# A change to a kernel

A Trainium2 kernel in Tile. Each change is traced through the code before it is run; then its result is given, and at the end why.

## The inputs

From the reference program:

~~~python
D_MODEL = 1024
BATCH = 1
SEQ = 512
DEPTH = 2
N_EVEN = (DEPTH + 1) // 2
N_ODD = DEPTH // 2
Q_BLOCK = 128
RMS_EPS = 1e-6
NEG_INF = -1e30
FOX_HEADS = 8
FOX_HEAD_DIM = 64
FOX_WIDTH = FOX_HEADS * FOX_HEAD_DIM
FORGET_BIAS_MEAN = 3.0
MLA_HEADS = 8
MLA_NOPE_DIM = 64
MLA_ROPE_DIM = 32
MLA_V_DIM = 64
MLA_Q_RANK = 384
MLA_KV_RANK = 256
ROPE_THETA = 10000.0
EVEN_IN_WIDTH = 3 * FOX_WIDTH + FOX_HEADS + MLA_Q_RANK + MLA_KV_RANK + MLA_ROPE_DIM
EVEN_MIX_WIDTH = FOX_WIDTH + MLA_HEADS * MLA_V_DIM
DIFF_HEADS = 8
DIFF_HEAD_DIM = 64
DIFF_V_DIM = 2 * DIFF_HEAD_DIM
ODD_IN_WIDTH = 4 * DIFF_HEADS * DIFF_HEAD_DIM + DIFF_HEADS * DIFF_V_DIM
ODD_MIX_WIDTH = DIFF_HEADS * DIFF_V_DIM
D_FF = 2816
CONV_WIDTH = 3
DEPTH_2 = 1
N_MIXERS = 2
DN_HEAD_DIM = 128
DN_HEADS = D_MODEL // DN_HEAD_DIM
DN_WIDTH = DN_HEADS * DN_HEAD_DIM
DN_CONV = 4
DN_CHUNK = 64
DN_IN = 4 * DN_WIDTH + 2 * DN_HEADS
SWA_HEAD_DIM = 64
SWA_HEADS = D_MODEL // SWA_HEAD_DIM
WINDOW = 128
def setup_inputs(seed=0):
    out = dict(first_inputs(seed))
    for name, value in second_inputs(seed + 1).items():
        if name != "x":
            out[name + "_2"] = value
    return out
def setup_inputs(seed=0):
    import zlib
    import numpy as np
    out = dict(_drawn_inputs(seed))
    spreads = {}
    factors = {'odd_lambda_k1': 2.72,
     'ffn_conv_b': 3.096,
     'norm_mix_2': 6.371,
     'norm_mlp_2': 18.443,
     'norm_final_2': 8.071,
     'dn_norm_w_2': 23.086}
    for name, (base, spread) in spreads.items():
        noise = np.random.default_rng([zlib.crc32(name.encode()), seed]).standard_normal(out[name].shape)
        drawn = base * np.exp(spread * noise) if base else spread * noise
        out[name] = jnp.asarray(drawn.astype(out[name].dtype))
    for name, factor in factors.items():
        out[name] = (out[name] * factor).astype(out[name].dtype)
    return out
~~~

## The kernel

This version passes the check below. Parts that the changes do not touch are left out, as marked.

~~~python
import math
from contextlib import ExitStack, contextmanager
from functools import partial
import numpy as np
import concourse.bass as bass
import concourse.tile as tile
from concourse import mybir
F32 = mybir.dt.float32
F32R = mybir.dt.float32r
BF16 = mybir.dt.bfloat16
U8 = mybir.dt.uint8
AF = mybir.ActivationFunctionType
ALU = mybir.AluOpType
AX = mybir.AxisListType
PSUM = bass.MemoryType.PSUM
S = 512
D = 1024
P = 128
NT = S // P
KC = D // P
EPS = 1e-6
NEG = -1e30
# ... lines 23 to 28 stand in the diff
EF = 2, 1, 2, 2, 1, 2, 2, 2, 2
EF0 = 3, 1, 1, 2, 1, 2, 2, 2, 2
LAMBDA_INIT = 0.8 - 0.6 * math.exp(-0.3 * 1)
class Out:
    def __init__(self, K, act, nk, wsrc):
        self.K, self.act, self.nk, self.wsrc = K, act, nk, wsrc
        self.banks, self.ws, self.done = {}, {}, set()
    def bank(self, h, t):
        pair = h, t // 2
        if pair not in self.banks:
            self.banks[pair] = [self.K.ps("abcd"[2 * h + t // 2], "o") for _ in range(2)]
        return self.banks[pair][t % 2]
    def weight(self, k, eng=None):
        if k not in self.ws:
            self.ws[k] = self.K.wtile(self.wsrc(k), eng=eng)
        return self.ws[k]
    def mm(self, k, t, h):
        if (k, t, h) in self.done:
            return
        self.done.add((k, t, h))
# ... lines 49 to 54 stand in the diff
    def __init__(self, nc, tc, a, ctx):
        self.nc, self.tc, self.a = nc, tc, a
        pool = lambda name, **kw: ctx.enter_context(tc.tile_pool(name=name, bufs=1, **kw))
        self.const = pool("const")
        self.hp = pool("hp")
        self.wp = pool("wp")
        self.small = pool("small")
        self.psum = pool("psum", space=PSUM)
        self.ident = self.const.tile([P, P], F32, name="ident")
        nc.gpsimd.dma_start(self.ident, a["cst_ident"])
        self.eps = self.const.tile([P, 1], F32, name="eps")
        nc.vector.memset(self.eps, EPS)
        self.one = self.const.tile([P, 1], F32, name="one")
        nc.vector.memset(self.one, 1.0)
        self.mhalf = self.const.tile([P, 1], F32, name="mhalf")
        nc.vector.memset(self.mhalf, -0.5)
        self.dram = pool("dram", space=bass.MemoryType.DRAM)
        self.open_x()
        ctx.callback(self.close_x)
        self.lnexp()
        self.hT = None
    def open_x(self):
        self.xp = self.tc.alloc_tile_pool(name="xp", bufs=1, side="right", reuse_waits="tile")
        self.sp = self.xp
        self.x = self.xp.tile([P, NT, D], F32, name="x")
    def close_x(self):
        self.xp.release()
    def spill_x(self):
        self.xd = self.dram.tile([P, NT * D], F32, name="xd")
        self.nc.sync.dma_start(self.xd, self.x.rearrange("p t d -> p (t d)"))
        self.close_x()
    def reload_x(self):
        self.open_x()
        for t in range(NT):
            self.nc.sync.dma_start(self.x[:, t, :], self.xd[:, t * D:(t + 1) * D])
    def pool(self, name, **kw):
        return self.tc.tile_pool(name=name, bufs=1, reuse_waits="tile", **kw)
    def pad(self, pool, nbytes):
        pool.tile([P, nbytes // 4], F32, name=f"pad{nbytes}")
    def ps(self, tag, name="ps"):
        return self.psum.tile([P, 512], F32, tag=tag, name=name, bufs=2)
    def scr(self, name="scr"):
        return self.sp.tile([P, D], F32, tag="scr", name=name, bufs=3)
    def halves(self, name):
        scr = self.scr(name)
        return scr[:, 0:512], scr[:, 512:]
    def junk(self):
        return self.sp.tile([P, D], BF16, tag="junk", name="junk")
# ... lines 103 to 107 left out
    def sm(self, shape, name, bufs=2):
        return self.small.tile(shape, F32, tag=name, name=name, bufs=bufs)
    def gain(self, row, n=D):
        g = self.sp.tile([P, D], F32, tag="gain", name="gain", bufs=2)
        self.nc.sync.dma_start(g[:, :n], row.partition_broadcast(P))
        return g
    def split(self, hi, lo, src, eng=None):
        i = self.nc.scalar.copy(hi, src)
        return i.ins, (eng or self.nc.vector).tensor_tensor(lo, src, hi.bitcast(F32), ALU.subtract).ins
    def wload(self, src, n=1024):
        raw = self.wp.tile([P, 1024], F32, tag="raw", name="raw", bufs=2)
        self.nc.sync.dma_start(raw[:, :n], src)
        return raw
    def wtile(self, src, n=1024, eng=None):
        return self.wsplit(self.wload(src, n), n, eng)
    def wsplit(self, raw, n=1024, eng=None):
        parts, lo = self.wsteps(raw, n, eng)
        lo()
        return parts
    def wsteps(self, raw, n=1024, eng=None):
        hi = self.wp.tile([P, 1024], F32R, tag="whi", name="whi", bufs=4)
        lo = self.wp.tile([P, 1024], F32R, tag="wlo", name="wlo", bufs=4)
        self.nc.scalar.copy(hi[:, :n], raw[:, :n])
        return (hi, lo), lambda: (eng or self.nc.vector).tensor_tensor(lo[:, :n], raw[:, :n], hi.bitcast(F32)[:, :n], ALU.subtract)
    def mm3(self, out, lhs, rhs, start, stop, **kw):
        mm = self.nc.tensor.matmul
        mm(out, lhs[0], rhs[0], start=start, stop=False, **kw)
        mm(out, lhs[0], rhs[1], start=False, stop=False, **kw)
        return mm(out, lhs[1], rhs[0], start=False, stop=stop, **kw)
    def lnexp(self):
        self.tc.keep_in_program_order(self.nc.scalar.preload_act_table_set("natural_log_exp_and_others"))
    def rstd(self, ss, n, name="rstd"):
        nc = self.nc
        w = int(ss.shape[1])
        u = self.sm([P, w], name + "u")
        r = self.sm([P, w], name + "r")
        nc.vector.tensor_scalar(u, ss, 1.0 / n, EPS, ALU.mult, ALU.add)
        nc.gpsimd.tensor_tensor(r, u, self.mhalf.to_broadcast([P, w]), ALU.pow)
        return r
    def new_hT(self):
        hi = self.hp.tile([P, KC, S], F32R, tag="hhi", name="hhi")
        lo = self.hp.tile([P, KC, S], F32R, tag="hlo", name="hlo")
        self.hT = (hi, lo)
    def scale(self, t):
        ss = self.sm([P, 1], "pn_ss")
        self.nc.scalar.activation(self.junk(), self.x[:, t, :], AF.Square, accum_out=ss)
        return self.rstd(ss, D, "pn_r")
    def prenorm(self, i):
        nc = self.nc
        self.new_hT()
        hi, lo = self.hT
        gain = self.gain(self.a["g_pre"][i])
        st = {}
        def scale(t):
            st[t] = self.scale(t)
        def mul(t):
            scr = self.scr("nrm")
            nc.vector.scalar_tensor_tensor(scr, self.x[:, t, :], st[t], gain, ALU.mult, ALU.mult)
            st[t] = scr
        def turn(t):
            scr = st[t]
            st[t] = [self.ps(("ac" if t < 2 else "bd")[half], "pn_t") for half in range(2)]
            for c in range(KC):
                j = c % 4
                nc.tensor.transpose(st[t][c // 4][:, j * P:(j + 1) * P], scr[:, c * P:(c + 1) * P], self.ident)
        def parts(t):
            for half in range(2):
                view = st[t][half].rearrange("p (j q) -> p j q", j=4)
                sl = (slice(None), slice(half * 4, half * 4 + 4), slice(t * P, (t + 1) * P))
                self.split(hi[sl], lo[sl], view)
        return scale, mul, turn, parts
    def postnorm_add(self, gain_row):
        nc = self.nc
        gain = self.gain(gain_row)
        st = {}
        def scale(t, ps):
            sq = self.junk()
            ss = self.sm([P, 2], "po_ss")
            for h in range(2):
                nc.scalar.activation(sq[:, h * 512:(h + 1) * 512], ps[h], AF.Square, accum_out=ss[:, h:h + 1])
            sum_ = self.sm([P, 1], "po_st")
            nc.vector.tensor_tensor(sum_, ss[:, 0:1], ss[:, 1:2], ALU.add)
            st[t] = self.rstd(sum_, D, "po_r"), self.scr("post")
        def mul(t, ps):
            scr = st[t][1]
            for h in range(2):
                c = slice(h * 512, (h + 1) * 512)
                nc.vector.tensor_tensor(scr[:, c], ps[h], gain[:, c], ALU.mult)
        def add(t, ps):
            r, scr = st[t]
            nc.vector.scalar_tensor_tensor(self.x[:, t, :], scr, r, self.x[:, t, :], ALU.mult, ALU.add)
        return scale, mul, add
    def plain_add(self):
        def nothing(t, ps):
            pass
        def add(t, ps):
            for h in range(2):
                c = slice(h * 512, (h + 1) * 512)
                self.nc.vector.tensor_tensor(self.x[:, t, c], ps[h], self.x[:, t, c], ALU.add)
        return nothing, nothing, add
    def proj_A(self, ps, w, M, nk, rhs, cols=slice(0, S), woff=0):
        for k in range(nk):
            self.step_A(ps, w, M, nk, rhs, k, cols, woff)
    def step_A(self, ps, w, M, nk, rhs, k, cols, woff=0):
        sl = slice(woff + k * M, woff + (k + 1) * M)
        self.mm3(ps[:M, cols], (w[0][:, sl], w[1][:, sl]), (rhs[0][:, k, cols], rhs[1][:, k, cols]),
                 k == 0, k == nk - 1)
    def proj_B(self, ps, t, ws, kper, N, lhs, ks=None, nk=KC):
# ... lines 216 to 221 left out
    def proj_out(self, out, finish, nxt=None, tail=4):
# ... lines 223 to 236 left out
        order = [(k, h) for k in range(body, nk) for h in range(2)]
        def block(t, i0=0, i1=2 * tail):
            for k, h in order[i0:i1]:
                out.mm(k, t, h)
        banks = lambda t: (out.bank(0, t), out.bank(1, t))
# ... lines 242 to 252 left out
        i, (srcs, run) = nxt
        f_scale, f_mul, f_add = (lambda t, f=f: f(t, banks(t)) for f in finish)
        E = mybir.EngineType
        scale, mul, turn, parts = self.prenorm(i)
        ws2 = []
        def weight(eng=None):
            if len(ws2) < len(srcs):
                ws2.append(self.wtile(*srcs[len(ws2)], eng=eng))
        with self.tc.manual_schedule(engines={E.PE, E.Activation, E.DVE}):
# ... lines 262 to 295 left out
            steps = run(ws2)
# ... lines 297 to 305 left out
    def transpose_P(self, PT, Pt, qb, name, copy=None):
# ... lines 307 to 312 left out
        src = pt[:, :n * P].rearrange("p (k q) -> p k q", k=n)
        copy = copy or (nc.vector.tensor_copy if qb % 2 else nc.scalar.copy)
        copy(dst, src)
    def head_pair(self, pp, score, v, vcol):
        nc = self.nc
        mm = nc.tensor.matmul
        PTs = [pp.tile([P, NT, S], F32, tag="PT", name="PT", bufs=2) for _ in range(2)]
        st = {}
# ... lines 321 to 339 left out
        def turn(qb, j):
            self.transpose_P(PTs[j], st[qb, j][0], qb, "ptr", nc.scalar.copy)
        po = []
        def pv():
# ... lines 344 to 360 left out
                mla = wo.tile([P, 4, S], F32R, name="mhi"), wo.tile([P, 4, S], F32R, name="mlo")
# ... lines 362 to 365 left out
    def _even_attention(self, pp, fox, oT, out):
        nc, a = self.nc, self.a
        hT = self.hT
        mm = nc.tensor.matmul
# ... lines 370 to 398 left out
        ps = self.ps("c", "kr")
# ... lines 400 to 405 left out
        nc.scalar.activation(e, e, AF.Exp, scale=-1.0)
        nc.scalar.activation(e, e, AF.Ln, bias=self.one[G, :])
# ... lines 408 to 427 left out
        E = mybir.EngineType
        rr = [(slice(64 * j, 64 * j + 64), slice(64 - 64 * j, 128 - 64 * j)) for j in range(2)]
        ws, w_lo = {}, {}
        def w_hi(name, src, n=1024, eng=None):
            ws[name], w_lo[name] = self.wsteps(self.wload(src, n), n, eng)
        def weight(name, src, n=1024, eng=None):
            w_hi(name, src, n, eng)
            w_lo[name]()
        def fox_project(i):
# ... lines 437 to 439 left out
            steps = [(1, lambda n=n, k=k, ps=ps: self.step_A(ps, ws[n, i], P, KC, hT, k, slice(0, S)))
# ... lines 441 to 461 left out
        def compress(c0, n, name, nw, cost):
            W = n * P
            kper = KC // nw
            steps = []
            turns = []
            def block(t):
                st = {}
                def step(k):
                    if k == 0:
                        st["ps"] = self.ps("c", "c")
                    self.proj_B(st["ps"], t, [ws[name, i] for i in range(nw)], kper, W, hT, [k])
                def stat():
                    ss = self.sm([P, 1], "c_ss")
                    nc.scalar.activation(self.junk()[:, 0:W], st["ps"][:, 0:W], AF.Square, accum_out=ss)
                    st["r"] = self.rstd(ss, W, "c_r")
                def norm():
                    st["c"] = self.scr("c")
                    nc.vector.scalar_tensor_tensor(st["c"][:, 0:W], st["ps"][:, 0:W], st["r"], gq[:, c0 * P:c0 * P + W], ALU.mult, ALU.mult)
                def turn():
                    st["pt"] = pt = self.ps("b", "ct")
                    for j in range(n):
                        nc.tensor.transpose(pt[:, j * P:(j + 1) * P], st["c"][:, j * P:(j + 1) * P], self.ident)
                def put():
                    sl = (slice(None), slice(c0, c0 + n), slice(t * P, (t + 1) * P))
                    self.split(cT[0][sl], cT[1][sl], st["pt"][:, :W].rearrange("p (j q) -> p j q", j=n))
                return [(cost, partial(step, k)) for k in range(KC)], stat, norm, turn, put
            return [block(t) for t in range(NT)]
        def flat(blocks, late=None):
            steps, rest = [], list(late or [])
# ... lines 491 to 509 left out
        class Head2:
            def __init__(h, i):
                h.i = i
                h.q, h.k = queries[i % 2], keys[i % 2]
                h.pq = {}
# ... lines 515 to 541 left out
        for c, step in steps:
# ... lines 543 to 545 left out
        for step in splits[1:]:
            step()
        pv_ = out_ = nothing
        with self.tc.manual_schedule(engines={E.PE, E.Activation, E.DVE}):
            for i in range(4):
                scores, divide, turn, pv, po = self.head_pair(pp, score, fv, 128 * i)
# ... lines 552 to 633 left out
        steps, late = flat(compress(0, 3, "cq", 4, 0.75), late[3:])
        for c, step in steps:
# ... lines 636 to 653 left out
        nxt = Head2(1)
# ... lines 655 to 657 left out
        with self.tc.manual_schedule(engines={E.PE, E.Activation, E.DVE}):
            for i in range(4):
                scores, divide, turn, pv, po = self.head_pair(pp, h.score, mv, 128 * i)
# ... lines 661 to 715 left out
                h, nxt = nxt, then
# ... lines 717 to 735 left out
    def _odd_attention(self, pp, ohi, olo, out):
        nc, a = self.nc, self.a
        hT = self.hT
        mm = nc.tensor.matmul
# ... lines 740 to 768 left out
        ws, w_lo = {}, [nothing] * 20
# ... lines 770 to 774 left out
        def project(h):
# ... lines 776 to 779 left out
            steps = [lambda i=i, k=k, ps=ps: self.step_A(ps, ws[2 * h + i], P, KC, hT, k, slice(0, S))
# ... lines 781 to 794 left out
        def attend(h):
            qs, ks = heads[h]
            bias = biases[h % 2]
# ... lines 798 to 829 left out
            def pv(qb):
# ... lines 831 to 846 left out
            def scale():
                r = st["r"]
                st["o"] = o = pp.tile([P, NT, P], F32, tag="o", name="o", bufs=1)
                nc.vector.tensor_tensor(o, po3, r.unsqueeze(2).to_broadcast([P, NT, P]), ALU.mult)
# ... lines 851 to 859 left out
        E = mybir.EngineType
# ... lines 861 to 865 left out
        for step in fills + splits:
# ... lines 867 to 871 left out
        with self.tc.manual_schedule(engines={E.PE, E.Activation, E.DVE}):
            pv_, norm_, scale_, turn_, lo_ = [nothing] * 5
            for h in range(8):
                scores, combine, turn_P, pv, norm, scale, turn_o, o_lo = attend(h)
# ... lines 876 to 945 left out
    def head_A(self, srcs):
        def run(ws):
            pss = [self.ps("ac"[i % 2], "head") for i in range(len(ws))]
            self.head = ws, pss
            return [partial(self.step_A, ps, w, P, KC, self.hT, k, slice(0, 256)) for w, ps in zip(ws, pss) for k in range(KC)]
        return [(src, 1024) for src in srcs], run
    def head_rest(self):
        ws, pss = self.head
        for w, ps in zip(ws, pss):
            self.proj_A(ps, w, P, KC, self.hT, slice(256, 512))
        return pss
    def head_B(self, srcs):
        def run(ws):
            pss = [self.ps("c", "headb") for t in range(2)]
            self.head = ws, pss
            return [partial(self.proj_B, pss[t], t, ws, 2, 512, self.hT, (k,)) for k in range(KC) for t in range(2)]
        return [(src, 1024) for src in srcs], run
    def head_block(self, t, ws=None):
        if ws is None and t < 2:
            return self.head[1][t]
        ps = self.ps("c", "tok")
        self.proj_B(ps, t, ws or self.head[0], 2, 512, self.hT)
        return ps
    def dn_head(self):
        w = self.a["dn_wqkv"]
        def run(ws):
            pss = [self.ps("acac"[i], "head") for i in range(4)]
            self.head = ws, pss
            return [partial(self.step_A, pss[i], ws[i], P if i else 40, KC, self.hT, k, slice(0, 256))
                    for i in range(4) for k in range(KC)]
        return [(self.a["dn_wba"], 8 * 40)] + [(w[i], 1024) for i in (1, 0, 4)], run
    def dn_head_rest(self, i):
        ws, pss = self.head
        self.proj_A(pss[i], ws[i], P if i else 40, KC, self.hT, slice(256, 512))
        return pss[i]
    def ffn_head(self, l):
        return self.head_A([self.a["ff_wup"][l, i] for i in range(4)])
    def mlp_head(self):
# ... lines 984 to 1013 stand in the diff
        with self.pool("dn_o") as op_:
            self.pad(op_, 384)
            wq = [op_.tile([P, 8, 4, 64], F32, tag=f"wq{t}", name=f"wq{t}") for t in range(NT)]
            new_parts = lambda t: op_.tile([P, 2, 8, P], F32R, tag=f"wq{t}", name=f"gp{t}")
            nw = op_.tile([P, 1], F32, name="dnw")
            nc.sync.dma_start(nw, a["dn_nw"])
            with self.pool("dn") as pp, self.smalls(pp):
                hd = [dict(h=h, wq=[w[:, h] for w in wq]) for h in range(8)]
                with self.pool("dn_t") as tp:
                    st = {}
# ... lines 1024 to 1031 left out
                    for _ in gates:
# ... lines 1033 to 1039 left out
                    for d in hd:
                        self._dn_v(tp, pp, st, d)
                        for _ in range(4):
                            next(solve, None)
                    for _ in solve:
# ... lines 1045 to 1048 left out
            self.proj_out(out, self.plain_add(), nxt)
    def _dn_tail(self, sp, pp, st, hd, new_parts, nw):
        nc, a = self.nc, self.a
        wz = lambda half: [self.wtile(a["dn_wz"][4 * half + i]) for i in range(4)]
# ... lines 1053 to 1062 left out
        for half in range(2):
# ... lines 1064 to 1076 left out
        with self.tc.manual_schedule(engines={mybir.EngineType.PE}):
# ... lines 1078 to 1114 left out
    def _dn_gates(self, tp, pp, st):
        nc, a = self.nc, self.a
        mm = nc.tensor.matmul
# ... lines 1118 to 1120 left out
        raw = tp.tile([P, 2, S], F32, tag="qk", name="dcst", bufs=2)
# ... lines 1122 to 1126 left out
        st["Z"] = [pp.tile([P, NT, 64], F32, name=f"Z{i}") for i in range(4)]
# ... lines 1128 to 1131 left out
        st["half"] = pp.tile([P, 2], F32, name="half")
        nc.vector.tensor_copy(st["half"], raw[:, 0, 322:324])
# ... lines 1134 to 1141 left out
        st["cw"] = pp.tile([P, 24, 4], F32, name="dcw")
# ... lines 1143 to 1145 left out
        ps = self.dn_head_rest(0)
# ... lines 1147 to 1153 left out
        def sm(name):
            return pp.tile([P, NT, 8], F32, name=name)
# ... lines 1156 to 1179 left out
        pg = self.ps("a", "gc")
# ... lines 1181 to 1190 left out
            nc.gpsimd.tensor_scalar(egm[:, :, c, :], eg, st["half"][:, c:c + 1], None, ALU.mult)
# ... lines 1192 to 1209 left out
        st.update(nlb=nlb, gc=gc, kd=kd, gl=gl, egm=egm, rows=rows, erows=erows)
    def _dn_conv(self, st, h, i, c):
        nc, cw = self.nc, st["cw"]
# ... lines 1213 to 1227 left out
        mm = nc.tensor.matmul
# ... lines 1229 to 1278 left out
    def _dn_v(self, tp, pp, st, d):
# ... lines 1280 to 1283 left out
        pv = self.ps("a", "vt")
# ... lines 1285 to 1288 left out
    def _dn_solve(self, tp, st):
# ... lines 1290 to 1295 left out
        A = tp.tile([n, 32, 32], F32, tag="A", name="A")
        V = tp.tile([n, 32, 32], F32, tag="V", name="V")
        nd = st["nd"]
        for b in range(4):
            src = bass.AP(tensor=nd.tensor, offset=nd.offset + 32 * b * 2048 + 32 * (b % 2), ap=[[64, 32], [2048, 32], [1, 32]])
# ... lines 1301 to 1316 left out
    def _dn_post(self, tp, pp, st, d):
        nc = self.nc
        mm = nc.tensor.matmul
        h, N = d["h"], d["N"]
        v3 = lambda ap: ap.rearrange("p (t d) -> p t d", t=NT)
        Z = st["Z"][h % 4]
# ... lines 1323 to 1335 left out
        py = self.ps("b", "Y")
# ... lines 1337 to 1354 left out
    def _dn_scan(self, pp, st, heads, grp):
        nc = self.nc
        mm = nc.tensor.matmul
# ... lines 1358 to 1361 left out
        for c in range(8):
# ... lines 1363 to 1365 left out
            p1 = self.ps(tag, "ws")
# ... lines 1367 to 1379 left out
            for i in range(4):
                mm(p1[ro, i * P:(i + 1) * P], heads[i]["attn"][r, t, :], dv(i), start=state is None and i == 0, stop=i == 3,
                   skip_group_check=True)
# ... lines 1383 to 1395 left out
        for step in self._dn_z_steps(sp, t, ws, z, 0):
            step()
        return z[0]
    def _dn_z_steps(self, sp, t, ws, z, key):
        got = []
        def step(k):
            if k == 0:
                got.append(self.ps("c", "z"))
            self.proj_B(got[0], t, ws, 2, 512, self.hT, (k,))
            if k == KC - 1:
                z[key] = sp.tile([P, 4, P], F32, tag="z", name="z", bufs=6)
                self.nc.scalar.activation(z[key], got[0].rearrange("p (h d) -> p h d", h=4), AF.Silu)
        return [partial(step, k) for k in range(KC)]
    def _dn_norm(self, sp, st, t, half):
        nc = self.nc
        hs = slice(4 * half, 4 * half + 4)
        junk = sp.tile([P, 4, P], F32, tag="junk", name="zj", bufs=2)
        nc.scalar.activation(junk, st["u"][:, t, hs, :], AF.Square)
        ss = self.sm([P, 4], "dz_ss", 2)
        nc.vector.tensor_reduce(ss, junk, axis=AX.X, op=ALU.add)
        nc.gpsimd.tensor_tensor(ss, ss, st["rq2"][:, t, hs], ALU.mult)
        nc.gpsimd.tensor_scalar(ss, ss, 1.0 / P, EPS, ALU.mult, ALU.add)
        r = self.sm([P, 4], "dz_r", 2)
# ... lines 1419 to 1421 left out
    def _dn_parts(self, st, t, half, z, r, gp, nw):
        nc = self.nc
        hs = slice(4 * half, 4 * half + 4)
        uv = st["u"][:, t, hs, :]
        nc.vector.tensor_tensor(z, z, r.unsqueeze(2).to_broadcast([P, 4, P]), ALU.mult)
        (nc.gpsimd if t < NT - 1 else nc.vector).tensor_tensor(uv, uv, z, ALU.mult)
        pt = self.ps("b", "ozt")
        for j in range(4):
            nc.tensor.transpose(pt[:, j * P:(j + 1) * P], uv[:, j, :], self.ident)
        pv = pt.rearrange("p (j s) -> p j s", j=4)
        hi, lo = gp[:, 0, hs, :], gp[:, 1, hs, :]
        nc.scalar.mul(hi, pv, nw)
        nc.vector.scalar_tensor_tensor(lo, pv, nw, hi.bitcast(F32), ALU.mult, ALU.subtract)
    def seven(self, q):
        nc = self.nc
        nc.vector.tensor_tensor(q[:, 2], q[:, 1], q[:, 7], ALU.subtract)
# ... lines 1438 to 1480 stand in the diff
            self.pad(pp, 384)
            def put(ps, t, h, sign):
                c = self.x[:, t, h * 512:h * 512 + 512]
                nc.vector.tensor_tensor(c, c, ps, ALU.add if sign > 0 else ALU.subtract)
            def up(part, j):
                if part == 0 and j < 2:
                    pss = first[2 * j:2 * j + 2]
                else:
                    pss = [self.ps("ab"[i], "up") for i in range(2)]
                    for i, ps in enumerate(pss):
                        self.proj_A(ps, self.wtile(a["ml_wup"][part * 8 + 2 * j + i]), P, KC, self.hT)
                q = pp.tile([P, 8, 256], F32, tag="q", name="q", bufs=1)
                for i, ps in enumerate(pss):
                    r = q[:, 0:2] if i else q[:, 6:8]
                    nc.scalar.activation(r, ps.rearrange("p (h s) -> p h s", h=2), AF.Relu)
                    nc.vector.tensor_tensor(r, r, r, ALU.mult)
                self.seven(q)
                return q
# ... lines 1499 to 1515 stand in the diff
        load = lambda t: nc.sync.dma_start(K.x[:, t, :], a["x"][t * P:(t + 1) * P, :])
        load(0)
        scale, mul, turn, parts = K.prenorm(0)
        E = mybir.EngineType
        with tc.manual_schedule(engines={E.PE, E.DVE, E.Activation}):
            scale(0)
            mul(0)
            ws = [K.wtile(a["ev_wv"][0])]
            load(1)
            turn(0)
            parts(0)
            scale(1)
            mul(1)
            ps = K.ps("c", "headb")
            K.proj_B(ps, 0, ws, 2, 512, K.hT, range(0, 2))
            ws.append(K.wtile(a["ev_wv"][1]))
            turn(1)
            parts(1)
            K.proj_B(ps, 0, ws, 2, 512, K.hT, range(2, 4))
            for i in range(2, 4):
                ws.append(K.wtile(a["ev_wv"][i]))
                K.proj_B(ps, 0, ws, 2, 512, K.hT, range(2 * i, 2 * i + 2))
        for t in range(2, NT):
            load(t)
            scale(t)
            mul(t)
        K.head = ws, [ps, K.ps("c", "headb")]
        K.proj_B(K.head[1][1], 1, ws, 2, 512, K.hT)
        for t in range(2, NT):
            turn(t)
            parts(t)
        K.even_mixer(a["g_post"][0], (1, K.ffn_head(0)))
        K.conv_ffn(0, a["g_post"][1], (2, K.head_B([a["od_wv"][i] for i in range(4)])))
        K.odd_mixer(a["g_post"][2], (3, K.ffn_head(1)))
        K.conv_ffn(1, a["g_post"][3], (4, K.dn_head()))
        K.deltanet((5, K.mlp_head()))
        gf = K.gain(a["g_pre"][6])
        def final(ps, t, last, sign):
            y, sq = K.scr("y"), K.junk()
            ss = K.sm([P, 2], "fin_ss")
# ... lines 1556 to 1578 left out
def pack_quarters(w):
    g = w.shape[0] // (4 * P)
    return w.reshape(g, 2, 2, P, 2, 512).transpose(0, 2, 4, 3, 1, 5).reshape(g, 4, P, 1024)
def consts():
# ... lines 1583 to 1600 left out
    same = blk[:, None] == blk[None, :]
    half = lambda b: np.repeat((blk == b).astype(np.float32)[:, None], P, 1)
# ... lines 1603 to 1620 left out
def pack(inp):
# ... lines 1622 to 1625 left out
    a["g_pre"] = np.stack([mp[0], fp[0], mp[1], fp[1], g["norm_mix_2"][0], g["norm_mlp_2"][0], g["norm_final_2"]])
    a["g_post"] = np.stack([mo[0], fo[0], mo[1], fo[1]])
    w = g["even_w_in"][0]
    r = np.arange
    sw = lambda base: np.concatenate([base + r(16, 32), base + r(16)])
    kr = 1544 + 640
    a["ev_wv"] = pack_B(w[:, 1024:1536], 2)
    a["ev_wkr"] = pack_A(w, np.concatenate([kr + r(32), sw(kr), 1536 + r(8)]))
    a["ev_wqk"] = np.stack([pack_A(w, (512 * (j % 2) + 128 * (j // 2)) + r(128)) for j in range(8)])
    a["ev_wcq"] = pack_B(w[:, 1544:1544 + 384], 2)
    a["ev_wckv"] = pack_B(w[:, 1928:1928 + 256], 4)
    a["ev_cnorm"] = np.concatenate([g["even_q_norm"][0], g["even_kv_norm"][0]])
    a["ev_bf"] = g["even_b_forget"][0].reshape(8, 1)
    uq, ukv = g["even_w_uq"][0], g["even_w_ukv"][0]
    a["ev_wuv"] = pack_B(ukv.reshape(256, 8, 128)[:, :, 64:].reshape(256, 512), 2)[0]
    t = []
    for i in range(4):
        parts = [pack_A(uq, np.concatenate([96 * h + r(96), sw(96 * h + 64)])) for h in (2 * i, 2 * i + 1)]
        kn = ukv.reshape(256, 8, 128)[:, 2 * i:2 * i + 2, :64].reshape(256, 128)
        t.append(np.concatenate(parts + [pack_A(kn, r(128))], 1))
    a["ev_wuqk"] = np.stack(t)
    a["ev_wout"] = g["even_w_out"][0].reshape(8, P, D)
    w = g["odd_w_in"][0]
    a["od_wqk"] = np.stack([pack_A(w, 1024 * (j % 2) + 128 * (j // 2) + r(128)) for j in range(16)])
    a["od_wv"] = np.concatenate([pack_B(w[:, 2048:2560], 2), pack_B(w[:, 2560:3072], 2)])
    a["od_lam"] = np.stack([g["odd_lambda_q1"][0], g["odd_lambda_k1"][0], g["odd_lambda_q2"][0], g["odd_lambda_k2"][0]])
    a["od_subln"] = g["odd_subln"][0].reshape(P, 1)
    a["od_wout"] = g["odd_w_out"][0].reshape(8, P, D)
    up = g["ffn_w_up"]
    a["ff_wup"] = np.stack([np.stack([pack_A(up[l], (DFF * (j % 2) + 128 * (j // 2)) + r(128)) for j in range(2 * NFF)])
# ... lines 1656 to 1662 stand in the diff
    ba[:, 0:8], ba[:, 32:40] = w[:, 4096:4104], w[:, 4104:4112]
    a["dn_wba"] = pack_A(ba, r(40))
    a["dn_wz"] = np.concatenate([pack_B(w[:, 3072:3584], 2), pack_B(w[:, 3584:4096], 2)])
    a["dn_conv"] = g["dn_conv_w_2"][0].reshape(4, 24, P).transpose(2, 1, 0)
    a["dn_gv"] = np.stack([g["dn_a_log_2"][0], g["dn_dt_bias_2"][0]])
    a["dn_nw"] = g["dn_norm_w_2"][0].reshape(P, 1)
    a["dn_wout"] = g["dn_w_out_2"][0].reshape(8, P, D)
    up = g["mlp_w_up_2"][0]
    a["ml_wup"] = np.stack([pack_A(up, 128 * j + r(128)) for j in range(32)])
    a["ml_wdown"] = pack_quarters(g["mlp_w_down_2"][0]).reshape(4, 2, 4, P, 1024)
    return {k: np.ascontiguousarray(v) for k, v in a.items()}
def kernel(**inputs):
# ... lines 1675 to 1678 left out
    a = {k: nc.dram_tensor("in_" + k, v.shape, mybir.dt.from_np(v.dtype), kind="ExternalInput").ap() for k, v in arrays.items()}
    a["out"] = nc.dram_tensor("out_0", (S, D), F32, kind="ExternalOutput").ap()
# ... lines 1681 to 1683 left out
    return r.results[0]["out_0"].reshape(1, S, D)
~~~

## The check

Each version is built for the chip and then run in the instruction-level simulator with its race detector on. The run must end, and the outputs must be finite and agree with the reference within bounds. A version can fail by a data race, a semaphore race, a deadlock, NaN or inf, wrong values, a read of memory that it has not written, or a refusal by the build. The simulator fills memory that was never written with NaN and refuses most reads of bytes that still belong to an earlier tile. Tile gives a tile its slot at its first write; tiles of one tag take their slots in the order in which the code first writes them, while other ready work may be reordered; a deadlock over slots is found when the kernel is built. The race detector takes semaphore waits and drains, with what follows from them, as order. Queue order serves between TensorE's matmuls and transposes, except in the row-tile case below; on another engine it does not order a compute instruction's write after an earlier compute instruction's read, whatever the distance. It also counts as data races, when nothing orders them, two engines on one PSUM bank and 32-partition quadrant, reads included; two matmuls from different row tiles of one tiling mode into one bank and quadrant; and two Pool instructions in which different Q7 cores both read or both write the same 16 partitions, the cores being counted from each operand's start partition. A wait on an engine's compute instruction covers its earlier compute instructions. Most reads of SBUF or PSUM bytes last written under another tensor's name are refused, padding included.

## Change 1, to the kernel above

~~~diff
--- before.py
+++ after.py
@@ -23,6 +23,7 @@
 DFF = 2816
 NFF = DFF // P
 DFF2 = 4096
+FPARTS = 3, 4, 4
 SPLIT = 8
 KA = 2
 FA, FB, FC, FD, FE = 6, 1, 1, 2, 1
@@ -49,6 +50,51 @@
         whi, wlo = self.weight(k)
         c = slice(h * 512, (h + 1) * 512)
         self.K.mm3(self.bank(h, t), self.act(k, t), (whi[:, c], wlo[:, c]), k == 0, k == self.nk - 1)
+class Seven:
+    PLAN = [(6, (0,), "X", 0, 0, 1), (2, (0, 1), "Z", 1, 1, -1), (0, (2,), "Y", 0, 0, 1), (3, (0, 3), "X", 0, 1, -1),
+            (5, (3,), "Z", 0, 1, -1), (4, (1, 3), "X", 1, 1, -1), (1, (0, 2), "X", 1, 0, 1)]
+    TAGS = {"X": "c", "Y": "a", "Z": "d"}
+    def __init__(self, K, pool, srcs):
+        self.K, self.srcs, self.A = K, srcs, []
+        self.banks, self.ws = {}, {}
+        self.raws = [[pool.tile([P, 1024], F32, tag="quarter", name="quarter", bufs=8) for _ in range(4)] for _ in srcs]
+    def load(self, g):
+        for raw, src in zip(self.raws[g], self.srcs[g]):
+            self.K.nc.sync.dma_start(raw[:, :src.shape[-1]], src)
+    def weights(self, i, eng=None):
+        if i > 6 or i in self.ws:
+            return
+        quarter, *others = self.PLAN[i][1]
+        for other in others:
+            for r, src in zip(self.raws, self.srcs):
+                self.K.nc.gpsimd.dma_start(r[quarter][:, :src[other].shape[-1]], src[other], accum_op=ALU.add)
+        self.ws[i] = [self.K.wsplit(r[quarter], src[quarter].shape[-1], eng) for r, src in zip(self.raws, self.srcs)]
+    def mm(self, i, j, b):
+        slot, _, bank = self.PLAN[i][:3]
+        if bank not in self.banks:
+            self.banks[bank] = [i] + [self.K.ps(self.TAGS[bank], bank) for _ in range(2)]
+        first = self.banks[bank][0] == i and j == 0
+        k, c = slice(b * P, b * P + P), slice(j % 2 * 512, j % 2 * 512 + 512)
+        w, (hi, lo) = self.ws[i][j // 2], self.A[j]
+        self.K.mm3(self.banks[bank][1 + b], (hi[:, slot, k], lo[:, slot, k]), (w[0][:, c], w[1][:, c]),
+                   first, j == len(self.A) - 1, skip_group_check=True)
+    def block(self, i, b):
+        for j in range(len(self.A)):
+            self.mm(i, j, b)
+    def sums(self, i, b):
+        _, _, bank, half, h, sign = self.PLAN[i]
+        return self.banks[bank][1 + b], 2 * half + b, h, sign
+    def run(self, i0, i1, put, done=None):
+        self.weights(i0)
+        for i in range(i0, i1):
+            self.weights(i + 1)
+            order = [(j, b) for j in range(len(self.A)) for b in range(2)]
+            if i > 3:
+                order.sort(key=lambda jb: jb[1])
+            for j, b in order:
+                self.mm(i, j, b)
+            for b in range(2):
+                (done if done and i in (4, 6) else put)(*self.sums(i, b))
 def parts(hi, lo):
     return lambda k, t: (hi[:, k, t * P:(t + 1) * P], lo[:, k, t * P:(t + 1) * P])
 class Kern:
@@ -984,30 +1030,151 @@
         return self.head_A([self.a["ml_wup"][i] for i in range(4)])
     def conv_ffn(self, l, gain_post, nxt):
         nc, a = self.nc, self.a
+        xd = self.dram.tile([P, NT, D], F32, name=f"xf{l}")
+        for t in range(NT):
+            nc.sync.dma_start(xd[:, t, :], self.x[:, t, :])
         with self.pool(f"ff{l}") as pp:
             cw = pp.tile([P, NFF, 4], F32, name="cw")
             nc.sync.dma_start(cw, a["ff_conv"][l])
-            self.pad(pp, 32 + 256 * l)
-            ahi = pp.tile([P, NFF, S], F32R, name="ahi")
-            alo = pp.tile([P, NFF, S], F32R, name="alo")
-            for j in range(NFF):
-                if j == 0:
-                    first = self.head_rest()
-                if j < 2:
-                    pg, pv = first[2 * j:2 * j + 2]
+            self.pad(pp, 32)
+            def up(pair):
+                q = pp.tile([P, 8, 256], F32, tag="q", name="q", bufs=1)
+                for i in range(2):
+                    j = 2 * pair + i
+                    if j < 2:
+                        pg, pv = first[2 * j:2 * j + 2]
+                    else:
+                        pg, pv = self.ps("a", "gate"), self.ps("b", "val")
+                        for m, ps in enumerate((pg, pv)):
+                            self.proj_A(ps, self.wtile(a["ff_wup"][l, 2 * j + m]), P, KC, self.hT)
+                    c = (q[:, 0:2] if i else q[:, 6:8]).rearrange("p h s -> p (h s)")
+                    nc.scalar.activation(c, pg, AF.Identity, bias=cw[:, j, 3:4], scale=cw[:, j, 2:3])
+                    for sft in (1, 2):
+                        nc.vector.scalar_tensor_tensor(c[:, sft:], pg[:, :S - sft], cw[:, j, 2 - sft:3 - sft], c[:, sft:],
+                                                       ALU.mult, ALU.add)
+                    nc.scalar.activation(c, c, AF.Gelu_apprx_tanh)
+                    nc.vector.tensor_tensor(c, c, pv, ALU.mult)
+                self.seven(q)
+                return q
+            touched = set()
+            def put(ps, t, h, sign):
+                c = self.x[:, t, h * 512:h * 512 + 512]
+                if (t, h) in touched:
+                    nc.vector.tensor_tensor(c, c, ps, ALU.add if sign > 0 else ALU.subtract)
                 else:
-                    pg, pv = self.ps("a", "gate"), self.ps("b", "val")
-                    for i, ps in enumerate((pg, pv)):
-                        self.proj_A(ps, self.wtile(a["ff_wup"][l, 2 * j + i]), P, KC, self.hT)
-                c = pp.tile([P, S], F32, tag="cv", name="cv", bufs=2)
-                nc.scalar.activation(c, pg, AF.Identity, bias=cw[:, j, 3:4], scale=cw[:, j, 2:3])
-                for sft in (1, 2):
-                    nc.vector.scalar_tensor_tensor(c[:, sft:], pg[:, :S - sft], cw[:, j, 2 - sft:3 - sft], c[:, sft:],
-                                                   ALU.mult, ALU.add)
-                nc.scalar.activation(c, c, AF.Gelu_apprx_tanh)
-                nc.vector.tensor_tensor(c, c, pv, ALU.mult)
-                self.split(ahi[:, j, :], alo[:, j, :], c)
-            self.proj_out(Out(self, parts(ahi, alo), NFF, lambda k: a["ff_wdown"][l, k]), self.postnorm_add(gain_post), nxt)
+                    nc.scalar.mul(c, ps, float(sign))
+                    touched.add((t, h))
+            first = self.head_rest()
+            q = up(0)
+            pair = 0
+            for part, n in enumerate(FPARTS):
+                srcs = [[a["ff_wq2"][l, pair // 2 + g, i] for i in range(4)] for g in range(n // 2)]
+                if n % 2:
+                    srcs.append([a["ff_wq1"][l, i] for i in range(4)])
+                down = Seven(self, pp, srcs)
+                for j in range(n):
+                    if j:
+                        q = up(pair + j)
+                    self.seven_parts(pp, down, q)
+                    if j % 2 == 0:
+                        down.load(j // 2)
+                pair += n
+                if pair < NFF // 2:
+                    q = up(pair)
+                    down.run(0, 7, put)
+                else:
+                    down.run(0, 4, put)
+                    self.ffn_tail(down, put, xd, gain_post, nxt)
+    def ffn_tail(self, down, put, xd, gain_row, nxt):
+        nc = self.nc
+        i, (srcs, run) = nxt
+        gain = self.gain(gain_row)
+        E = mybir.EngineType
+        scale, mul, turn, parts = self.prenorm(i)
+        col = lambda h: slice(h * 512, h * 512 + 512)
+        ws2, xr, st = [], {}, {}
+        def weight(eng=None):
+            if len(ws2) < len(srcs):
+                ws2.append(self.wtile(*srcs[len(ws2)], eng=eng))
+        def reload(t):
+            xr[t] = self.scr("xr")
+            nc.sync.dma_start(xr[t], xd[:, t, :])
+        def square(t, h):
+            if t not in st:
+                st[t] = self.sm([P, 2], "po_ss")
+            nc.scalar.activation(self.junk()[:, col(h)], self.x[:, t, col(h)], AF.Square, accum_out=st[t][:, h:h + 1])
+        def gained(t, h):
+            nc.vector.tensor_tensor(self.x[:, t, col(h)], self.x[:, t, col(h)], gain[:, col(h)], ALU.mult)
+        def half(t, h):
+            square(t, h)
+            gained(t, h)
+        def root(t):
+            sum_ = self.sm([P, 1], "po_st")
+            nc.vector.tensor_tensor(sum_, st[t][:, 0:1], st[t][:, 1:2], ALU.add)
+            st[t] = self.rstd(sum_, D, "po_r")
+        def add(t):
+            nc.vector.scalar_tensor_tensor(self.x[:, t, :], self.x[:, t, :], st[t], xr[t], ALU.mult, ALU.add)
+        with self.tc.manual_schedule(engines={E.PE, E.Activation, E.DVE}):
+            reload(0)
+            reload(1)
+            down.weights(5)
+            half(0, 0)
+            half(1, 0)
+            down.block(4, 0)
+            put(*down.sums(4, 0))
+            down.weights(6)
+            half(0, 1)
+            root(0)
+            down.block(4, 1)
+            put(*down.sums(4, 1))
+            add(0)
+            half(1, 1)
+            root(1)
+            scale(0)
+            down.block(5, 0)
+            put(*down.sums(5, 0))
+            mul(0)
+            add(1)
+            scale(1)
+            down.block(5, 1)
+            put(*down.sums(5, 1))
+            reload(2)
+            half(2, 1)
+            down.block(6, 0)
+            turn(0)
+            mul(1)
+            parts(0)
+            put(*down.sums(6, 0))
+            down.block(6, 1)
+            weight(nc.gpsimd)
+            turn(1)
+            weight()
+            parts(1)
+            reload(3)
+            half(2, 0)
+            root(2)
+            put(*down.sums(6, 1))
+            half(3, 1)
+            half(3, 0)
+            add(2)
+            root(3)
+            weight()
+            scale(2)
+            add(3)
+            weight(nc.gpsimd)
+            mul(2)
+            scale(3)
+            mul(3)
+            steps = run(ws2)
+            n = len(steps)
+            for j, step in enumerate(steps):
+                step()
+                if j == n * 3 // 4:
+                    turn(2)
+                    parts(2)
+                if j == n * 29 // 32:
+                    turn(3)
+                    parts(3)
     def deltanet(self, nxt):
         nc, a = self.nc, self.a
         self.spill_x()
@@ -1438,43 +1605,10 @@
         nc.vector.scalar_tensor_tensor(q[:, 3], q[:, 2], -1.0, q[:, 6], ALU.mult, ALU.subtract)
         nc.vector.tensor_tensor(q[:, 4], q[:, 6], q[:, 7], ALU.subtract)
         nc.vector.scalar_tensor_tensor(q[:, 5], q[:, 3], -1.0, q[:, 0], ALU.mult, ALU.subtract)
-    def quarters(self, pool, srcs):
-        got = []
-        for src in srcs:
-            got.append(pool.tile([P, 1024], F32, tag="quarter", name="quarter", bufs=8))
-            self.nc.sync.dma_start(got[-1], src)
-        return got
-    def seven_out(self, A, raws, put, done):
-        nc = self.nc
-        n = len(A)
-        tags = {"X": "c", "Y": "a", "Z": "d"}
-        held = {}
-        def ready(quarter, *others):
-            for other in others:
-                for r in raws:
-                    nc.vector.tensor_tensor(r[quarter], r[quarter], r[other], ALU.add)
-            return [self.wsplit(r[quarter]) for r in raws]
-        plan = [(6, (0,), "X", (put, 0, 0, 1)), (2, (0, 1), "Z", (put, 1, 1, -1)), (0, (2,), "Y", (put, 0, 0, 1)),
-                (3, (0, 3), "X", (put, 0, 1, -1)), (5, (3,), "Z", (done, 0, 1, -1)),
-                (4, (1, 3), "X", (put, 1, 1, -1)), (1, (0, 2), "X", (done, 1, 0, 1))]
-        ws = ready(*plan[0][1])
-        for i, (slot, _, bank, (take, half, h, sign)) in enumerate(plan):
-            nxt = ready(*plan[i + 1][1]) if i < 6 else None
-            start = bank not in held
-            if start:
-                held[bank] = [self.ps(tags[bank], bank) for _ in range(2)]
-            ps = held[bank]
-            order = [(j, b) for j in range(n) for b in range(2)]
-            if i > 3:
-                order.sort(key=lambda jb: jb[1])
-            for j, b in order:
-                k, c = slice(b * P, b * P + P), slice(j % 2 * 512, j % 2 * 512 + 512)
-                w, (hi, lo) = ws[j // 2], A[j]
-                self.mm3(ps[b], (hi[:, slot, k], lo[:, slot, k]), (w[0][:, c], w[1][:, c]),
-                         start and j == 0, j == n - 1, skip_group_check=True)
-            for b in range(2):
-                take(ps[b], 2 * half + b, h, sign)
-            ws = nxt
+    def seven_parts(self, pool, down, q):
+        j = len(down.A)
+        down.A.append([pool.tile([P, 7, 256], F32R, tag=f"{n}{j}", name=n, bufs=1) for n in ("mhi", "mlo")])
+        self.split(*down.A[j], q[:, 0:7])
     def mlp(self, final):
         nc, a = self.nc, self.a
         with self.pool("mlp") as pp:
@@ -1499,17 +1633,16 @@
             first = self.head_rest()
             q = up(0, 0)
             for part in range(4):
-                A, raws = [], []
+                down = Seven(self, pp, [[a["ml_wdown"][part, g, i] for i in range(4)] for g in range(2)])
                 for j in range(4):
                     if j:
                         q = up(part, j)
-                    A.append([pp.tile([P, 7, 256], F32R, tag=f"{n}{j}", name=n, bufs=1) for n in ("mhi", "mlo")])
-                    self.split(*A[j], q[:, 0:7])
+                    self.seven_parts(pp, down, q)
                     if j % 2 == 0:
-                        raws.append(self.quarters(pp, [a["ml_wdown"][part, j // 2, i] for i in range(4)]))
+                        down.load(j // 2)
                 if part < 3:
                     q = up(part + 1, 0)
-                self.seven_out(A, raws, put, put if part < 3 else final)
+                down.run(0, 7, put, final if part == 3 else None)
 def build(nc, tc, a):
     with ExitStack() as ctx:
         K = Kern(nc, tc, a, ctx)
@@ -1656,7 +1789,10 @@
                             for l in range(2)])
     cw = np.concatenate([g["ffn_conv_w"], g["ffn_conv_b"][:, None, :]], 1)
     a["ff_conv"] = np.ascontiguousarray(cw.reshape(2, 4, NFF, P).transpose(0, 3, 2, 1))
-    a["ff_wdown"] = g["ffn_w_down"].reshape(2, NFF, P, D)
+    wd = g["ffn_w_down"]
+    cut = 4 * P, 6 * P
+    a["ff_wq2"] = np.stack([pack_quarters(np.concatenate([wd[l, :cut[0]], wd[l, cut[1]:]])) for l in range(2)])
+    a["ff_wq1"] = wd[:, cut[0]:cut[1]].reshape(2, 2, P, 2, 512).transpose(0, 1, 3, 2, 4).reshape(2, 4, P, 512)
     w = g["dn_w_in_2"][0]
     a["dn_wqkv"] = np.stack([pack_A(w, 1024 * (j % 3) + 128 * (j // 3) + r(128)) for j in range(24)])
     ba = np.zeros((D, 40), np.float32)
~~~

### Trace

1. Inventory, in diff order.
- `FPARTS = 3, 4, 4`: pairs per part.
- `Seven`: tag `quarter` (8 buffers), `whi`/`wlo`, PSUM tags X:"c", Y:"a", Z:"d". Sums come from accumulating DMAs on gpsimd.
- `conv_ffn`: DRAM tile `xf{l}`, tile `q`, pad 32, `x` overwritten by `put`, parts run through `Seven`.
- `ffn_tail`: manual order on PE, Activation and DVE. Tags `scr`, `gain`, `hhi`/`hlo`; turns on PSUM "ac"/"bd".
- `quarters` and `seven_out` removed; `seven_parts` added (`mhi{j}`, `mlo{j}`).
- `mlp`: moved onto `Seven`.
- `pack`: `ff_wq2`, `ff_wq1` replace `ff_wdown`.

2. Do the packings match the indices? NFF = 2816/128 = 22, so 11 pairs = 3+4+4. `wq2` drops rows 512..767, leaving 2560 rows = 5 groups of 512. Part 0 (pair 0) uses group 0 and `wq1` (pair 2, rows 512..767). Part 1 (pair 3) uses groups 1 and 2; part 2 (pair 7) uses 3 and 4. `pack_quarters` orders quarters as (row half, column half) with columns (pair, 512). `wq1` has the same quarters at width 512. For j=2, `j % 2 * 512` = 0 and `ws[i][1]` holds 512 columns, which fits.

3. Do the DMA sums equal the old vector sums? Quarter 0 goes B0, then +B1 (i=1), +B3 (i=3), +B2 (i=6). Quarter 1 gets +B3 at i=5. Every "other" was unmodified in the old code when added (r1 at i=1, r3 at i=3 and 5, r2 at i=6), so DRAM sources give the same values. The Trainium skill's DMA page allows accumulate only from GpSimd, and `nc.gpsimd.dma_start(... accum_op=ALU.add)` complies. It also demands a wait on an earlier DMA to the same bytes. The destination is a tile, so Tile places the wait between the sync load, each accumulate and the readers.

4. Is `x` handled right? `xd` copies x before any `put`; the write-after-read is on the same tile and is tracked. The first visits of all eight (t,h) happen in part 0: i=0 (0/1,h0), i=1 (2/3,h1), i=3 (0/1,h1), i=6 (2/3,h0). These use `scalar.mul(c, ps, ±1)`; later visits use the vector engine. X keeps accumulating across i=0,3,5,6 with start only at i=0, as in the removed code. So x holds the FFN output, and `add` restores the residual from `xr`.

5. Space in the `ff` pool: q 8192, quarter 8*4096 = 32768, parts 4*2*7168 = 57344, cw 352, pad 32: 98688 bytes. The passing `mlp` pool has the same q, quarters and parts plus pad 384: 98304+384 = 98688. Equal, with the same outer pools open, so it fits.

6. Weight slots in the tail: `whi` has 4. `down.weights(6)` stands before `down.block(4, 1)` while ws[4] and ws[5] fill all four. Does that lock? The ACT copy waits for ws[4]'s last reader in block(4,1). That block is on PE and needs only ws[4], A and the Z bank already opened; nothing later on ACT or DVE feeds it. It stalls and then proceeds.

7. `scr` slots (3): xr0, xr1, nrm0 at `mul(0)`; xr2 takes xr0's slot after add(0). nrm1 takes xr1's after add(1), and xr3 takes nrm0's after turn(0). Each releaser precedes its taker, provided turn(0) runs.

8. PSUM slots in the tail. `down.run(0, 4, put)` opens X at i=0 as two tiles of tag "c", and `ps` gives `bufs=2`, so both "c" slots are X0 and X1. X is used again at i=5 and i=6, so neither is released before the i=6 puts. Tag "a" is free after the Y puts, "d" after i=4.

9. Now the printed order: `down.block(6, 0)`, `turn(0)`, `mul(1)`, `parts(0)`, `put(*down.sums(6, 0))`, `down.block(6, 1)`, `turn(1)`, `parts(1)`, ..., `put(*down.sums(6, 1))`. What does turn(0) allocate? `self.ps(("ac" if t < 2 else "bd")[half], "pn_t")`, so half 0 on "a" and half 1 on "c". Transposes c=4..7 write the "c" tile, a third tile of a two-slot tag.

10. Who frees a "c" slot? X0's last accessor is `put(*down.sums(6, 0))`: sums gives `banks["X"][1]`, t=2, h=0. That pair is already touched, so this is a vector `tensor_tensor`. It stands after parts(0). parts(0) contains a vector subtract (`lo`) for half 1, reading the "c" tile that turn(0) must write. X1 needs block(6,1), behind turn(0) on PE, and its put later still.

11. Could DVE run the put ahead of parts(0)? The block is under `manual_schedule(engines={E.PE, E.Activation, E.DVE})`, which by its name and by its hand-interleaved uses keeps those engines in written order. The Trainium skill says VectorE is strict FIFO, so once emitted in that order the put cannot pass. The cycle: turn(0) on PE waits for the put's release; the put on DVE waits behind parts(0); parts(0) waits for turn(0). It closes in layer 0 already, since `K.conv_ffn(0, ...)` runs the tail with t=0.

12. Does another path avoid it? `prenorm` is unchanged, and the old caller `proj_out` is a different route whose bank order does not carry over. turn(1) repeats the problem: its "c" tile would also precede the put of X1. `mlp` has no tail turns and finishes X by `final`, so it is unaffected.

13. Weighing. Packing, sums, space, the residual and weight slots close. One fault remains: the third tile of tag "c" in `turn(0)`, certain if manual order is program order. It concerns slot allocation, so the build would meet it before any value is computed. The forecast is a deadlock over PSUM slots in `ffn_tail`.

Verdict before the run: it deadlocks (chance of passing: 7 in 100).

### Result

The version deadlocked.

~~~text
DeadlockException: Deadlock detected!
Tile gain_7407 (needed by I-7408, InstDMACopy from kernel.py::158) is waiting for a slot of tag 'gain' (without tag= or offset=, a tile's tag is its name) of pool 'xp' (bufs=2); all of that tag's slots are held by gain_5166, gain_5170.
Tile raw_5393 (needed by I-5394, InstDMACopy from kernel.py::165) is waiting for a slot of tag 'raw' (without tag= or offset=, a tile's tag is its name) of pool 'wp' (bufs=2); all of that tag's slots are held by raw_5341, raw_5357.
Tile pn_t_5313 (needed by I-5318, InstMatmult from kernel.py::218) is waiting for a slot of tag 'c' of pool 'psum' (bufs=2); all of that tag's slots are held by X_5030, X_5031.
Tile xr_5367 (needed by I-5368, InstDMACopy from kernel.py::1101) is waiting for a slot of tag 'scr' of pool 'xp' (bufs=3); all of that tag's slots are held by nrm_5271, nrm_5322, xr_5294.
If the tiles on a line above must be live at the same time, raise bufs= for their tag or give some of them another tag.
  line 1817, in kernel: with tile.TileContext(nc) as tc:
~~~

## Trying a fix

Steps 8 to 11 found it: `pn_t_5313`, needed by I-5318, is the third tag-`c` tile, behind `X_5030` and `X_5031`; the put releasing the first stands after `parts(0)`. The `xr_5367`, `raw_5393` and `gain_7407` waits are downstream. That put must precede `turn(0)`.

~~~diff
--- before.py
+++ after.py
@@ -1142,8 +1142,8 @@
             half(2, 1)
             down.block(6, 0)
+            put(*down.sums(6, 0))
             turn(0)
             mul(1)
             parts(0)
-            put(*down.sums(6, 0))
             down.block(6, 1)
             weight(nc.gpsimd)
~~~

The put needs only `block(6, 0)`, so X0's slot is free for `turn(0)`. `parts(0)` then frees it for `turn(1)`, and `put(*down.sums(6, 1))` frees X1 before the head steps. The `scr` takers still follow their releasers, and weights one to four follow the last readers of `ws[5]` and `ws[6]`. No space is added. The remaining risk is a fault in the accumulating DMAs or the packing that the build stop hid. Chance of passing: 82 in 100.

The patched version passed the check.

The run bears out the moved put as a cure for the deadlock, without touching the change's aims; the patched version was not run on a chip. The fifth transpose of `turn(0)`, and `down.block(6, 1)` behind it, wait for that put. "That put must precede `turn(0)`" is too strong. The put is on DVE and `turn(0)` on PE, so it is enough that the put stands before `parts(0)`, whose subtract waits for `turn(0)`. Tags "b" and "d" also have no unread tile there.

## Why change 1 failed

The deciding rule comes from Tile and from the message: a tag has as many slots as its `bufs`, and a further tile waits for the last reader of one of them. Under `manual_schedule` that reader must not stand, on its own engine where that is one of the ordered engines, behind an instruction that waits for the new tile's first write, directly or through other engines. A reader on another engine may be written later than that first write: the copies of `down.weights(6)` wait for `down.block(4, 1)`, which is written after them, and the patched version passes. Here the put stood on DVE behind `parts(0)`, which waits for `turn(0)`. Before the change, `seven_out` served only `mlp`, which turns no next block's rows while X is unread, and `conv_ffn` went through `proj_out`.

On a chip. The build stops while the instructions are being ordered, so no program exists and nothing reaches a chip.

The trace in hindsight. The forecast was right; steps 8 to 11 decided it. One claim is false, in step 12; it does not touch the verdict. Step 11 took the meaning of `manual_schedule` from its name and use; the deadlock bears it out. Step 7's count of `scr` fits the holders: two `nrm` tiles and one `xr`. Step 12's claim that `turn(1)` repeats the problem is wrong: its "c" tile does precede the put of X1, but already in the failing version `put(*down.sums(6, 0))` stands before `turn(1)` and would free X0's slot, and the "c" tile of `turn(0)` is read by `parts(0)` before that, so one of the two slots is open. In the patched version `turn(1)` keeps "ac" and stands before the put of X1, and it passes. The pass also agrees with steps 2 to 6, since packing, DMA sums, space and weight order are unchanged in it.

To carry over. When work is interleaved into a hand-ordered tail, list for each PSUM tag the tiles still unread at that point, and check that the instruction that frees each new tile's slot can run without that tile: neither it nor anything it waits for, the instructions before it on its ordered engine included, may wait for the new tile's first write.
